# A change to a kernel

A Trainium2 kernel in raw Bass. Each change is traced through the code before it is run; then its result is given, and at the end why.

## The inputs

From the reference program:

~~~python
D_MODEL = 1024
BATCH = 1
SEQ = 512
DEPTH = 2
DEC_BATCH = 8
DEC_SEQ = 4
PAST_LEN = 1024
PAGE_SIZE = 128
N_ATTN_LAYERS = (DEPTH + 1) // 2
N_CONV_LAYERS = DEPTH // 2
A_WIDTH = D_MODEL // 2
HD_A = 64
H_A = A_WIDTH // (2 * HD_A)
DK_A = 2 * HD_A
DV_A = 2 * HD_A
B_WIDTH = D_MODEL - A_WIDTH
CONV_B_WIDTH = 31
C_WIDTH = D_MODEL
CONV_C_WIDTH = 3
IN_EVEN = 3 * A_WIDTH + 2 * B_WIDTH
N_GROUPS = 4
EXPERTS_PER_GROUP = 8
N_EXPERTS = N_GROUPS * EXPERTS_PER_GROUP
TOP_K_IN_GROUP = 2
F_EXPERT = 512
MOE_BLOCK = 128
Q_BLOCK = 128
ALIBI_MAX = 8.0
EPS = 1e-6
NEG_BIG = -1e30
kernel_name = 'hybrid_diffattn_conformer_shortconv_hmoe_step'
~~~

The reference program's inputs, by name, type and shape:

~~~text
x_prompt: float32 [1, 512, 1024]
x_sample: float32 [8, 4, 1024]
cache_k: float32 [1, 80, 128, 4, 128]
cache_v: float32 [1, 80, 128, 4, 128]
state_conv_b: float32 [1, 8, 30, 512]
state_conv_c: float32 [1, 8, 2, 1024]
page_table: int32 [8, 8]
c_prompt: float32 [1, 1024]
c_sample: float32 [8, 1024]
norm_mix_g: float32 [2, 1024]
norm_ffn_g: float32 [2, 1024]
w_ada: float32 [2, 1024, 6144]
b_ada: float32 [2, 6144]
w_in_a: float32 [1, 1024, 2560]
q_norm_g: float32 [1, 2, 64]
k_norm_g: float32 [1, 2, 64]
lam_q1: float32 [1, 64]
lam_k1: float32 [1, 64]
lam_q2: float32 [1, 64]
lam_k2: float32 [1, 64]
subln_g: float32 [1, 128]
convb_w: float32 [1, 31, 1, 512]
convb_b: float32 [1, 512]
convb_ln_g: float32 [1, 512]
convb_ln_b: float32 [1, 512]
w_out_a: float32 [1, 1024, 1024]
w_in_c: float32 [1, 1024, 3072]
convc_w: float32 [1, 3, 1, 1024]
w_out_c: float32 [1, 1024, 1024]
w_group: float32 [2, 1024, 4]
b_group: float32 [2, 4]
w_router: float32 [2, 1024, 32]
b_router: float32 [2, 32]
w_gate_up: float32 [2, 32, 1024, 1024]
w_down: float32 [2, 32, 512, 1024]
~~~

## The kernel

This version passes the check below. Parts that the changes do not touch are left out, as marked.

~~~python
from contextlib import ExitStack
import numpy as np
import concourse.bass as bass
from concourse import mybir
F32 = mybir.dt.float32
I32 = mybir.dt.int32
ALU = mybir.AluOpType
ACT = mybir.ActivationFunctionType
AX = mybir.AxisListType.X
P = 128
D = 1024
KD = D // P
TP, NSEQ, TS = 512, 8, 4
NS = NSEQ * TS
T = TP + NS
NT = TP // P + 1
LS = NT - 1
H, HD = 4, 64
PAST, PAGE = 1024, 128
NPG = PAST // PAGE
BW = 31
# ... lines 22 to 34 stand in the diff
NR = E + G
MODS = 6
SLOT = 4096
NSLOT = 6
NRING = 9
C_ID, C_ONE, C_UP, C_I32, C_I32M, C_GRPM, C_I32N, C_ROW, C_FAR, C_PASS, C_EPS, C_SUM, NC = (
# ... lines 41 to 43 left out
def constants():
    c = np.zeros((P, NC), np.float32)
    p = np.arange(P)
    turn = np.arange(E)
# ... lines 48 to 50 left out
    c[:, C_I32:C_I32 + E] = np.arange(E)
    c[:, C_I32M:C_I32M + E] = np.arange(E) - 99
    c[:, C_GRPM:C_GRPM + E] = np.arange(E) // EG - 99
# ... lines 54 to 60 stand in the diff
    return c
def slot_numbers():
    return np.tile(np.arange(NB * CAP, dtype=np.float32), (P, 1))
# ... lines 64 to 68 left out
def sample_bias():
# ... lines 70 to 75 left out
    for g in range(2):
        dist = t[:, None] - (key % TS)[None, :]
        new.append(np.where((key[None, :] // TS == 4 * g + b[:, None]) & (dist >= 0), slope[:, None] * dist, -BIG))
    to = np.arange(64)
    own = (to // 16 == b[:, None]) & (to // 4 % 4 == h[:, None]) & (to % 4 == t[:, None])
# ... lines 81 to 107 stand in the diff
            return ctx.enter_context(nc.sbuf_tensor(name, shape, dt))
        def sem(name):
            return ctx.enter_context(nc.semaphore(name))
        ring = sb("ring", [P, NSLOT, SLOT])
        X = sb("X", [P, NT, D])
        M_ = sb("M", [P, M_W + W_N])
# ... lines 114 to 116 left out
        C = sb("C", [P, NC])
        modT = sb("modT", [P, 2 * MODS * KD, 9])
        scT = sb("scT", [P, 4, KD, 9])
# ... lines 120 to 131 left out
        ps = ctx.enter_context(nc.psum_tensor("ps", [P, 8, 512], F32))
        x_dram = nc.dram_tensor("x_rows", (XR, D), F32).ap()
        ident, ones, upper = C[:, C_ID:C_ID + P], C[:, C_ONE:C_ONE + P], C[:, C_UP:C_UP + P]
# ... lines 135 to 141 left out
        def w(at, *dims, rows=P, of=W, base=0):
            v = of[0:rows, base + at:base + at + int(np.prod(dims))]
            if len(dims) == 1:
                return v
            n = "abcd"[:len(dims)]
            return v.rearrange(f"p ({' '.join(n)}) -> p {' '.join(n)}", **dict(zip(n, dims)))
# ... lines 148 to 157 left out
        KT = hflat[:, H * T:2 * H * T].rearrange("p (h t) -> p h t", h=H)
        sq = hflat[:, 2 * H * T:2 * H * T + 512]
        zT = hflat[:, 0:KD * T].rearrange("p (c t) -> p c t", c=KD)
# ... lines 161 to 168 stand in the diff
            return ring[:, s, :] if s < NSLOT else M_[:, M_SLOT[s - NSLOT]:M_SLOT[s - NSLOT] + SLOT]
        tflat = hT[:, :, :].rearrange("p c t -> p (c t)")
        in_turn = (LS,) + tuple(range(LS))
# ... lines 172 to 179 left out
        def store_rows(eng, at, y, done_sem, parts=2):
            r, n = P // parts, D // parts
            for z in range(parts):
                eng.dma_start(x_dram[at, n * z:n * z + n], y[r * z:r * z + r, :]).then_inc(done_sem, 16)
# ... lines 184 to 191 left out
        def mod(l, m):
            return modT[:, MODS * KD * l + KD * m:MODS * KD * l + KD * m + KD, :]
        slot_in = [sem(f"slot_in{s}") for s in range(NRING)]
        v_in = [sem(f"v_in{j}") for j in range(2)]
        phase_end = sem("phase_end")
        S = {n: sem(n) for n in (
# ... lines 198 to 202 left out
            "on_sq on_mm on_root on_ok ln_mm ln_x ln_sq ln_root ln_n out_dma "
            "bch_mm cg_ok z_ok vs_in vs_tr vs_ok vo_tr vo_ok dve carried rows_set pad_set c_in misc_in route_in").split()}
# ... lines 205 to 221 stand in the diff
            return steps.index((c, k)) + 1
# ... lines 223 to 232 left out
        base_in = [in0, in1]
        def linker(eng, name):
            n = [0]
            def link(ins):
                n[0] += 1
                ins.then_inc(S[name], 1)
                eng.wait_ge(S[name], n[0])
            return link
        def meet(eng, k):
            eng.drain().then_inc(phase_end, 1)
# ... lines 243 to 250 stand in the diff
                with eng.Fori(0, ways[0]) as i:
                    at = first + i * int(np.prod(ways[1:]))
                    with eng.If(passes > at):
# ... lines 254 to 257 left out
                    eng.nop()
            with eng.If(passes > 1):
                before = eng.value_load(tab[l][0:1, 1, bass.ds(e, 1)], min_val=0, max_val=XTRA - 1)
# ... lines 261 to 275 stand in the diff
        @block.sync
        def _(sp):
            def load(s, src):
                sp.dma_start(ring[:, s, :].rearrange("p (k n) -> p k n", k=KD), src).then_inc(slot_in[s], 16)
# ... lines 280 to 286 left out
            for s, col in enumerate((3, 4, 0, 1, 2)):
                if s >= 2:
                    sp.wait_ge(S["ada_mm"], s - 1)
# ... lines 290 to 309 left out
            for n in range(ADA0 + 1, ADA):
                if n < ADA0 + 4:
                    sp.wait_ge(S["tok_mm"], NT * (n - ADA0))
                else:
                    sp.wait_ge(S["ada_mm"], n - 3)
                ada_load(n)
            sp.wait_ge(S["ada_mm"], ADA - 3)
            load(5, wouta[:, :, 0:512])
            sp.wait_ge(S["ada_mm"], ADA)
            load(4, wouta[:, :, 512:1024])
            for n in range(2, NSEQ):
                sp.wait_ge(S["sp_kt"], 8 * (n - 1))
                cache(n % 2, n, ck)
            for n in (6, 7):
# ... lines 324 to 330 stand in the diff
                    sp.dma_start(slot(3 * j + k).rearrange("p (k n) -> p k n", k=4), src).then_inc(
                        slot_in[3 * j + k], 16)
                for s in range(NSLOT):
                    if l == 0 and s < 4:
                        sp.wait_ge(S["sp_ov"], (6, 7, 5, 8)[s])
                    elif l == 0:
                        layer_wait(sp, 0, "wo_mm", NT if s == 5 else 2 * NT)
                    elif s < 2:
                        layer_wait(sp, 1, "wo_mm", NT * (s + 1))
                    else:
                        sp.wait_ge(S["bch_mm"], 4 * (s // 3 + 1))
# ... lines 342 to 351 stand in the diff
                        sp.wait_ge(M[name], done(l, n))
                        part(e, i % 3, k)
                with sp.Fori(0, 2) as q:
# ... lines 355 to 358 left out
            def slots_done(l, n):
                for k, name in enumerate(("g0_mm", "gu_mm", "down_mm")):
                    sp.wait_ge(M[name], done(l, n))
# ... lines 362 to 377 left out
        def _(pe):
            mm, tr = nc.tensor.matmul, nc.tensor.transpose
# ... lines 380 to 383 left out
            pe.sem_inc(F["products"], 4)
# ... lines 385 to 430 left out
            def norm_transposes(l):
# ... lines 432 to 439 left out
                for c in range(KD):
                    x = tr(ps[:, 4, NS * c:NS * c + NS], Hb[0:NS, LS, P * c:P * c + P], ident[0:NS, 0:NS])
# ... lines 442 to 459 stand in the diff
                    for i in range(NT):
                        u = n * NT + i
                        if i == LS - 1:
# ... lines 463 to 702 left out
            mm(ps[:, 4, 0:H * NS], ones, sq[:, 0:H * NS], start=True, stop=True).then_inc(S["on_mm"], 1)
            pe.wait_ge(S["on_root"], H + 1)
            h_spreads(0)
            layer_wait(pe, 0, "bc_ev", 4)
            spread(0, 3, mod(0, 2), 0).then_inc(L["gate_mm"], 1)
            meet(pe, 5)
            layer_wait(pe, 0, "gate_ev", 4)
            out_proj(0, hT, (5, 4), (in0[5], in0[4]))
            def ffn(l, k0):
                layer_wait(pe, l, "wo_mul", 2 * NT)
                def logits(i):
                    layer_wait(pe, l, "ev2a", min(2 * i + 2, 2 * LS + 1))
# ... lines 715 to 721 left out
                for i in range(LS):
                    layer_wait(pe, l, "h_ok", i + 1)
# ... lines 724 to 731 left out
                layer_wait(pe, l, "h_ok", NT)
# ... lines 733 to 735 left out
                logits(LS - 1)
                logits(LS)
                layer_wait(pe, l, "r_ok", 1)
# ... lines 739 to 843 stand in the diff
            h_spreads(1)
# ... lines 845 to 886 left out
            for c in range(KD):
                tr(ps[0:2, c // 4, P * (c % 4):P * (c % 4) + P], vK[:, c, :], ident)
            for c in range(KD):
                x = tr(ps[0:NS, 2 + c // 4, P * (c % 4):P * (c % 4) + P], vN[:, c, :], ident)
            x.then_inc(S["vo_tr"], 1)
            spread(1, 3, mod(1, 2), 4).then_inc(L["gate_mm"], 1)
            pe.wait_ge(S["vo_ok"], 4)
            out_proj(1, zT, (0, 1), (in1[0], in1[1]))
            ffn(1, 8)
        @block.scalar
        def _(act):
            fn = nc.scalar.activation
            def copy(out, src, **k):
                return fn(out, src, ACT.Copy, **k)
            def ld(dst, src, name="params_in"):
# ... lines 902 to 909 stand in the diff
            ld(C[:, :], a["consts"], "c_in")
            act.dma_start(X[:, 0:4, :], a["x_prompt"][0].rearrange("(i p) d -> p i d", p=P)).then_inc(S["x_in"], 16)
            act.dma_start(X[0:NS, LS, :], a["x_sample"].rearrange("s t d -> (s t) d")).then_inc(S["x_in"], 16)
# ... lines 913 to 922 left out
            fn(W[0:9, W_C:W_C + D], W[0:9, W_C:W_C + D], ACT.Silu).then_inc(S["c_ev"], 1)
# ... lines 924 to 969 left out
            def gates(l, name, to=w(W_G, D), to_s=w(W_GS, D, rows=NS), b=4):
                layer_wait(act, l, name + "_mm", 1)
                for z in range(2):
                    copy(to[:, 512 * z:512 * z + 512], ps[:, b + z, :]).then_inc(L[name + "_ev"], 1)
                    copy(to_s[:, 512 * z:512 * z + 512], ps[0:NS, b + 2 + z, :]).then_inc(L[name + "_ev"], 1)
# ... lines 975 to 1125 left out
            fn(sq[:, 0:H * NS].rearrange("p (h t) -> p h t", h=H), hT[:, 0:H, TP:T], ACT.Square).then_inc(S["on_sq"], 1)
            act.wait_ge(S["on_mm"], H + 1)
            root(w(W_RN, H * NS), ps[:, 4, 0:H * NS], 2 * HD).then_inc(S["on_root"], 1)
            h_rows(0)
# ... lines 1130 to 1137 stand in the diff
                    r = rows(i)
                    layer_wait(act, l, "wo_add", NT + i + 1)
                    fn(w(W_SC, D, rows=r), X[0:r, i, :], ACT.Square, accum_out=st[0:r, i:i + 1]).then_inc(L["rms2_sum"], 1)
                    layer_wait(act, l, "rms2_sum", i + 1)
                    root(st[0:r, 8 + i:9 + i], st[0:r, i:i + 1], D).then_inc(L["rms2_root"], 1)
                for i in range(LS):
                    for z in range(2):
                        layer_wait(act, l, "tr2", 2 * i + z + 1)
                        copy(hT[:, 4 * z:4 * z + 4, toks(i)], bank(2 * (i % 2) + z, 4, P)).then_inc(L["ev2a"], 1)
                layer_wait(act, l, "tr2", 2 * LS + 1)
                copy(hT[:, :, TP:T], bank(4, KD, NS)).then_inc(L["ev2a"], 1)
# ... lines 1149 to 1198 stand in the diff
                ya = y_pair(i, 0)
                fn(ya, ya, ACT.Copy, scale=wts[0:rows(i), 0, i:i + 1]).then_inc(L["y_w1"], 1)
            def norm_tile(j):
                i, r = in_turn[j], rows(in_turn[j])
                layer_wait(act, 0, "y_add", j + 1)
                fn(Hb[0:r, i, :], X[0:r, i, :], ACT.Square, accum_out=st[0:r, i:i + 1]).then_inc(L["rms1_sum"], 1)
# ... lines 1205 to 1212 stand in the diff
                if j + 1 < NT:
                    combine(0, j + 1)
                norm_tile(j)
            act.dma_start(w(W_ST, D, rows=16), a["state_conv_c"][0].rearrange("s t c -> (s t) c")).then_inc(S["vs_in"], 16)
            for c in range(0, KD, 2):
                layer_wait(act, 1, "tr1", c + 2)
                fn(hT[:, c, 0:TP], ps[:, c, :], ACT.Identity, scale=scT[:, 1, c, 0:1],
                   bias=mod(1, 0)[:, c, 0:1]).then_inc(L["ev1a"], 1)
# ... lines 1221 to 1251 left out
        def _(dve):
# ... lines 1253 to 1255 left out
            def b3(x, n):
                return x.unsqueeze(len(x.shape)).to_broadcast(list(x.shape) + [n])
# ... lines 1258 to 1306 left out
            def conv_step(n):
# ... lines 1308 to 1310 left out
                to = V[:, c if c < 3 else LS, :] if k % 2 else cv[:, c, 0:TP]
# ... lines 1312 to 1451 left out
            def gather(i):
                n = order_v[i]
                dve.wait_ge(S["sp_ot"], i + 1)
                v.tensor_copy(hT[:, 0:H, TP + TS * n:TP + TS * n + TS], bank(3, H, TS)).then_inc(
# ... lines 1456 to 1467 left out
            shares(1)
# ... lines 1469 to 1479 stand in the diff
                link(v.reciprocal(st[0:r, 16 + i:17 + i], st[0:r, 8 + i:9 + i]))
# ... lines 1481 to 1484 left out
                tt(hv, hv, w(W_BP if i < LS else W_BS, D, rows=r), ALU.add).then_inc(L["h_ok"], 1)
# ... lines 1486 to 1488 left out
            link(v.reciprocal(rn, rn))
            stt(out=hT[:, 0:H, TP:T], in0=hT[:, 0:H, TP:T], scalar=subg, in1=rn, op0=ALU.mult, op1=ALU.mult).then_inc(
                S["on_ok"], 1)
            layer_wait(dve, 0, "bc_mm", 1)
            repeat(mod(0, 2))
            meet(dve, 5)
            def out_mul(l):
                layer_wait(dve, l, "gate_ev", 4)
                for u in range(2 * NT):
# ... lines 1498 to 1501 left out
                    tt(w(W_YB, 2, 512, rows=rows(i))[:, u % 2, :], ps[0:rows(i), u % 4, :],
                       w((W_G if i < LS else W_GS) + 512 * z, 512, rows=rows(i)), ALU.mult).then_inc(L["wo_mul"], 1)
                    if l == 0 and u > NT:
                        h_tile(l, u - NT - 1)
            out_mul(0)
            def ffn(l, k0):
                for i in range(LS if l == 0 else 0, NT):
                    h_tile(l, i)
                repeat(mod(l, 5))
                lg = w(R_LG, NT, NR)
                me, cc, t1, m2, pr = (w(x, NT, E) for x in (R_ME, R_CC, R_T, R_M2, R_PR))
                hot, mh = w(R_HOT, 2, NT, E), w(R_MH, 2, NT, E)
                cum = w(R_CUM, NT + 1, E)
                ex, pa, pb = (w(R_EX + 48 * n, 48) for n in range(3))
# ... lines 1516 to 1552 left out
                v.tensor_copy(st[:, 86:87], st[:, 80:81]).then_inc(L["r_dif"], 1)
# ... lines 1554 to 1570 left out
                v.tensor_copy(idx[:, :, :].rearrange("p k i -> p (k i)"), st[:, 24:24 + 2 * NT]).then_inc(L["idx_ok"], 1)
                link(ts(tab[l][:, 0, :], ex[0:1, 16:48], 1.0, None, ALU.add))
                link(tt(late[:, 0:1], late[:, 0:1], pa[:, 47:48], ALU.add))
                v.tensor_copy(tab[l][:, 1, :], bef[0:1, :]).then_inc(L["bounds"], 1)
                layer_wait(dve, l, "r_exp", 1)
# ... lines 1576 to 1579 left out
                link(tt(w2, w1, st[:, 76:81], ALU.mult))
# ... lines 1581 to 1622 stand in the diff
                layer_wait(dve, 1, "rms1_root", j + 1)
# ... lines 1624 to 1628 left out
            for j in range(NT):
# ... lines 1630 to 1632 left out
                if j == 1:
# ... lines 1634 to 1636 left out
                    tt(hs, hs, b3(mod(1, 0)[:, :, 1:9], TS), ALU.add).then_inc(L["ev1d"], 1)
# ... lines 1638 to 1647 left out
            for c in range(KD):
# ... lines 1649 to 1658 left out
                for k in (1, 2):
                    link(stt(out=y3[:, 0:TP], in0=vp[:, k:k + TP], scalar=ccw[:, k, c:c + 1], in1=y3[:, 0:TP],
                             op0=ALU.mult, op1=ALU.add))
                    link(stt(out=y3s, in0=vS[:, c, :, k:k + TS], scalar=ccw[:, k, c:c + 1], in1=y3s,
                             op0=ALU.mult, op1=ALU.add))
                link(tt(zT[:, c, 0:TP], y3[:, 0:TP], ps[:, b, :], ALU.mult))
                tt(zT[:, c, TP:T], y3[:, TP:T], smp_done[c // 4][:, c % 4, 0, :], ALU.mult).then_inc(S["z_ok"], 1)
            meet(dve, 7)
            repeat(mod(1, 2))
            out_mul(1)
            ffn(1, 8)
            for j in range(NT):
                combine(1, j)
        @block.gpsimd
        def _(pool):
            g = nc.gpsimd
            meet(pool, 0)
            for u in range(2 * NT):
# ... lines 1677 to 1680 left out
                g.tensor_tensor(rv, rv, qkg[0:r, u // NT:u // NT + 1, :].to_broadcast([r, H, P]), ALU.mult).then_inc(
# ... lines 1682 to 1721 left out
            def ffn(l, k0):
                layer_wait(pool, l, "h_ok", NT)
                layer_wait(pool, l, "idx_ok", 1)
                for i in range(NT):
                    for k in range(2):
                        g.indirect_dma_start(out=x_dram, out_offset=bass.IndirectOffsetOnAxis(
                            ap=idx[0:rows(i), k, i:i + 1], axis=0), in_=Hb[0:rows(i), i, :], in_offset=None,
                            bounds_check=XR - 1, oob_is_err=False).then_inc(L["disp"], 16)
# ... lines 1730 to 1744 stand in the diff
                carry(pool)
                for i in in_turn:
                    for k in range(2):
                        g.indirect_dma_start(out=y_pair(i, k), out_offset=None, in_=x_dram,
                                             in_offset=bass.IndirectOffsetOnAxis(ap=idx[0:rows(i), k, i:i + 1], axis=0),
                                             bounds_check=XR - 1, oob_is_err=False).then_inc(y_in[i], 16)
# ... lines 1751 to 1768 left out
    given.update(consts=constants(), prompt_bias=prompt_bias(), sample_bias=sample_bias(), slot_numbers=slot_numbers())
# ... lines 1770 to 1777 left out
~~~

## The check

Each version is built for the chip and then run in the instruction-level simulator with its race detector on. The run must end, and the outputs must be finite and agree with the reference within bounds. A version can fail by a data race, a semaphore race, a deadlock, NaN or inf, wrong values, a read of memory that it has not written, or a refusal by the build. The simulator fills memory that was never written with NaN and refuses most reads of bytes that still belong to an earlier tile. The race detector takes semaphore waits and drains, with what follows from them, as order. Queue order serves between TensorE's matmuls and transposes, except in the row-tile case below; on another engine it does not order a compute instruction's write after an earlier compute instruction's read, whatever the distance. It also counts as data races, when nothing orders them, two engines on one PSUM bank and 32-partition quadrant, reads included; two matmuls from different row tiles of one tiling mode into one bank and quadrant; and two Pool instructions in which different Q7 cores both read or both write the same 16 partitions, the cores being counted from each operand's start partition. A wait on an engine's compute instruction covers its earlier compute instructions. Most reads of SBUF or PSUM bytes last written under another tensor's name are refused, padding included.

## Change 1, to the kernel above

~~~diff
--- before.py
+++ after.py
@@ -22,13 +22,14 @@
 PAD = BW - 1
 E, G, EG = 32, 4, 8
 FE = 512
-CAP = 64
+CAP = 32
 XC = 32
 NB = 1 + 16
 assert CAP + XC * (NB - 1) >= T
-PAIRS = E // 2
+GROUPS = -(-E // 3)
+NEAR = (E + 1) * CAP
 XTRA = 2 * (2 * T // XC)
-XR = -(-(E * CAP + (XTRA + NB - 1) * XC) // P) * P
+XR = -(-(NEAR + (XTRA + NB - 1) * XC) // P) * P
 BIG = 1e30
 EPS = 1e-6
 LAM_INIT = 0.2
@@ -54,7 +55,7 @@
     tok = p[:, None] + P * np.arange(NT)
     c[:, C_I32N:C_I32N + NT * E] = np.where(tok[:, :, None] < T, expert_of(turn) - 99, -1).reshape(P, -1)
     c[:, C_ROW:C_ROW + E] = CAP * turn
-    c[:, C_FAR:C_FAR + E] = E * CAP - CAP - CAP * turn
+    c[:, C_FAR:C_FAR + E] = NEAR - CAP - CAP * turn
     c[:, C_PASS:C_PASS + NB - 1] = CAP + XC * np.arange(NB - 1)
     c[:, C_EPS] = EPS
     c[:, C_SUM:C_SUM + 32] = (p[:, None] % 32) == np.arange(32)
@@ -81,27 +82,28 @@
     return np.concatenate([past] + new + [own & (m[:, None] == k) for k in range(2)], 1).astype(np.float32)
 W_PRM, W_C, W_LAM = 0, 512, 1536
 W_U, W_US, W_CV, W_V, W_RAW, W_SG = 0, 2168, 3256, 5432, 7992, 9528
-W_N = W_SG + T
+W_N = 10240
+assert W_SG + T <= W_N
 W_PT, W_E = W_RAW, W_CV
 W_QB, W_S, W_KT, W_PS, W_OS, W_CM = 1216, 2240, 3296, 7992, 8568, 9592
 W_RN = W_US
 W_VP, W_CG, W_Y3, W_VS, W_VK, W_VN, W_ST = 0, 514, 1602, 2146, 2530, 2546, 3072
 W_AP, W_BP, W_AS, W_BS = 4096, 5120, 6144, 7168
 R_LG, R_ME, R_HOT, R_CC, R_CUM, R_T, R_M2, R_PR, R_MH, R_TH, R_EX = (
-    2048, 2232, 2392, 2712, 2872, 3064, 3224, 3384, 3544, 3864, 4376)
+    4096, 4280, 4440, 4760, 4920, 5112, 5272, 5432, 5592, 5912, 6424)
 assert R_TH + E * (NB - 1) <= R_EX
 M_HB, M_HT, M_W = 0, NT * D, NT * D + KD * T
-M_XG, M_XT, M_Y = M_HB, M_HB + 1024, M_HB + 4096
-M_HH, M_HHT, M_XT2, M_HH2, M_HHT2, M_Y2, M_END = M_HT, M_HT + 512, M_HT + 1024, M_HT + 1280, M_HT + 1408, M_HT + 1536, M_HT + 1792
-M_SLOT = (M_END + SLOT, M_END + 2 * SLOT, M_END)
-W_G2, T_G2S = 8704, 3072
+M_XG, M_XT, M_Y, M_HH, M_HHT, M_XT2, M_HH2, M_HHT2, M_Y2 = (
+    M_HB + np.array([0, 1024, 1792, 2560, 2944, 3328, 3584, 3712, 3840])).tolist()
+M_SLOT = (M_HT, M_HT + SLOT, M_HT + 2 * SLOT)
+W_G2, W_G2S = 8960, 7936
+M_RB = M_HT + 3328
 W_ROW = 2048
 W_AR = W_US + 512
 W_G, W_YB, W_SC, W_GS = 0, 1024, 2048, 8192
-W_RA, W_RB = 9760, 8448
-assert W_RA + KD * NS <= W_N and W_RB + KD * NS <= W_G2 and R_EX + 6 * 48 <= W_BP
-assert M_W + W_G2 + D <= M_SLOT[1] + SLOT <= M_W + W_RA and M_SLOT[1] <= M_W + W_G2 and M_W + R_EX + 6 * 48 <= M_SLOT[1]
-assert M_SLOT[2] <= M_HT + T_G2S and M_HT + T_G2S + D <= M_W
+W_RA, W_RB = 9984, 8448
+assert W_RA + KD * NS <= W_N and W_G2 + D <= W_RA and W_G2S + D <= W_G2 and M_Y2 + 256 <= M_HB + LS * D
+assert M_SLOT[2] + SLOT <= M_W + W_G2S and M_SLOT[2] <= M_W + R_LG and M_SLOT[1] >= M_HT + KD * T - D
 def hybrid_step(nc, a, o):
     with ExitStack() as ctx:
         def sb(name, shape, dt=F32):
@@ -161,8 +163,9 @@
         vS, vK, vN = w(W_VS, KD, NSEQ, 2 + TS), w(W_VK, KD, 2), w(W_VN, KD, NS)
         def m(at, *dims):
             return w(at - M_W, *dims, of=M_, base=M_W)
-        xg, xT = m(M_XG, D), m(M_XT, 3, KD, P)
-        hh, hhT, yh = m(M_HH, 2, 256), m(M_HHT, 2, 2, P), m(M_Y, 2, 512)
+        xg, xT = m(M_XG, D)[0:3 * CAP], m(M_XT, KD, 3 * CAP)
+        hh, hhT, yh = m(M_HH, 3, P), m(M_HHT, 3, 4, CAP), m(M_Y, 3, 256)
+        rep_b = (w(W_RB, KD, NS), m(M_RB, KD, NS))
         xg2, xT2 = X[XC:2 * XC, LS, :], m(M_XT2, KD, XC)
         hh2, hhT2, yh2 = m(M_HH2, P), m(M_HHT2, 4, XC), m(M_Y2, 256)
         def slot(s):
@@ -205,17 +208,17 @@
         per_layer = dict(rms1_sum=NT, rms1_root=1, rms1_inv=1, rms2_sum=NT, rms2_root=NT, xn_a=2, xn_d=3, tr1=KD + 1,
                          ev1a=4, ev1d=5, gate_mm=1, gate_ev=4, wo_mm=2 * NT, wo_mul=2 * NT, wo_add=2 * NT, bc_mm=1,
                          bc_ev=8, rep_ok=4, h_ok=NT, disp=32 * NT, tr2=2 * LS + 1, ev2a=2 * LS + 1, lg_mm=1,
-                         r_dif=1, r_exp=1, r_ok=1, cnt_mm=1, idx_ok=1, bounds=1, gate2_mm=2,
+                         r_dif=1, r_exp=1, r_ok=1, cnt_mm=1, idx_ok=1, bounds=1, gate2_mm=1,
                          gate2_ev=4, y_w1=NT, y_add=NT)
         L = {n: sem(n) for n in per_layer}
         def layer_wait(eng, l, name, n):
             eng.wait_ge(L[name], per_layer[name] * l + n)
         M = {n: sem("m_" + n) for n in "xt_mm xa_ok xd_ok g0_mm gu_mm silu_ok h_ok ht_mm ht_ok down_mm y_ok".split()}
         x_in = sem("x_rows_in")
-        y_out = [sem(f"y_rows_out{j}") for j in range(2)]
+        y_out = [sem(f"y_rows_out{j}") for j in range(3)]
         y_in = [sem(f"y_pair_in{i}") for i in range(NT)]
         F = {n: sem("f_" + n) for n in "gathered products act dve stored".split()}
-        AHEAD = 2
+        AHEAD = 3
         steps = [(c, k) for c in range(4) for k in range(BW + 1)]
         WITH_U, WITH_QK = 18, 8
         def conv_done(c, k):
@@ -243,8 +246,10 @@
             eng.wait_ge(phase_end, 4 * (k + 1))
         def done(l, n):
             return n + (E * l + AHEAD + 1)
-        def pdone(l, p):
-            return p + (PAIRS * l + AHEAD + 1)
+        def gdone(l, q):
+            return q + (GROUPS * l + AHEAD + 1)
+        def stored(l, j):
+            return 64 * len(range(j, E, 3)) * l + 64
         def further(eng, l, e, one_pass, ways=(4, 4)):
             passes = eng.value_load(tab[l][0:1, 0, bass.ds(e, 1)], min_val=1, max_val=NB)
             def some(ways, first, before):
@@ -261,15 +266,12 @@
                 some(ways, 1, before)
                 eng.nop()
             eng.nop()
-        def each_expert(eng, step, between=lambda: None):
-            with eng.Fori(0, E // 6) as q:
-                for i in range(0, 6, 2):
-                    p = 3 * q + i // 2
-                    step(6 * q + i, 0, p, i // 2, (i % 3, 2 * q + i // 3), first=True)
-                    step(6 * q + i + 1, 1, p, i // 2, ((i + 1) % 3, 2 * q + (i + 1) // 3), nxt=((i // 2 + 1) % 3, p + 1))
-            between()
-            step(E - 2, 0, PAIRS - 1, 0, (0, E // 3))
-            step(E - 1, 1, PAIRS - 1, 0, (1, E // 3))
+        def each_expert(eng, step):
+            with eng.Fori(0, E // 3) as q:
+                for j in range(3):
+                    step(3 * q + j, j, q, more=True)
+            for j in range(E % 3):
+                step(E - E % 3 + j, j, E // 3)
         def carry(eng):
             eng.sem_inc(S["carried"], 1)
         block = ctx.enter_context(nc.Block())
@@ -324,7 +326,7 @@
                 sp.wait_ge(S["sp_kt"], 8 * (n + 1))
                 cache(n % 2, n, cvd)
             def experts(l):
-                gu = a["w_gate_up"][l].rearrange("e (k p) n -> e p k n", p=P)
+                gu = a["w_gate_up"][l].rearrange("e (p k) n -> e p k n", p=P)
                 dn = a["w_down"][l].rearrange("e (k p) n -> e p k n", p=P)
                 def part(e, j, k):
                     src = gu[e, :, 4 * k:4 * k + 4, :] if k < 2 else dn[e, :, :, :]
@@ -342,10 +344,10 @@
                     part(EG * (s // 3), s // 3, s % 3)
                 layer_wait(sp, l, "h_ok", NT)
                 layer_wait(sp, l, "lg_mm", 1)
+                part(2 * EG, 2, 0)
                 part(2 * EG, 2, 1)
+                layer_wait(sp, l, "bounds", 1)
                 part(2 * EG, 2, 2)
-                layer_wait(sp, l, "bounds", 1)
-                part(2 * EG, 2, 0)
                 def step(q, i):
                     n, e = 12 * q + i, EG * ((i + 3) % G) + 3 * q + (i + 3) // G
                     for k, name in enumerate(("g0_mm", "gu_mm", "down_mm")):
@@ -442,18 +444,18 @@
                 x.then_inc(L["tr1"], 1)
                 layer_wait(pe, l, "ev1a", 4)
                 layer_wait(pe, l, "ev1d", 5)
-            def spread(l, n, src, b0, at=W_RA):
+            def spread(l, n, src, b0, rep=w(W_RA, KD, NS)):
                 for c in range(KD):
                     mm(ps[:, b0 + c // 4, P * (c % 4):P * (c % 4) + P], src[:, c, 0:1].to_broadcast([P, P]), ident,
                        start=True, stop=True)
                 layer_wait(pe, l, "rep_ok", n)
                 for c in range(KD):
-                    x = mm(ps[0:NS, b0 + 2 + c // 4, P * (c % 4):P * (c % 4) + P], w(at, KD, NS)[:, c, :], ident,
+                    x = mm(ps[0:NS, b0 + 2 + c // 4, P * (c % 4):P * (c % 4) + P], rep[:, c, :], ident,
                            start=True, stop=True)
                 return x
             def h_spreads(l):
                 spread(l, 1, scT[:, 2 + l, :, :], 0)
-                spread(l, 2, mod(l, 3), 4, W_RB).then_inc(L["bc_mm"], 1)
+                spread(l, 2, mod(l, 3), 4, rep_b[l]).then_inc(L["bc_mm"], 1)
             def out_proj(l, yT, slots, arrived):
                 for n, s in enumerate(slots):
                     pe.wait_ge(slot_in[s], arrived[n])
@@ -739,105 +741,82 @@
                 mm(ps[:, 6, 0:E * NT + E], ones, w(R_CUM, E * NT + E), start=True, stop=False, skip_group_check=True)
                 mm(ps[:, 6, 0:E * NT], upper, w(R_CC, E * NT), start=False, stop=True, skip_group_check=True).then_inc(
                     L["cnt_mm"], 1)
+                spread(l, 4, mod(l, 5), 0).then_inc(L["gate2_mm"], 1)
                 meet(pe, k0)
-                def gate_up(xt, j, group, half, signal):
+                def gate_up(xt, j, half):
                     for k in range(4 * half, 4 * half + 4):
-                        at = slot(3 * group + half)[:, D * (k % 4):D * (k % 4) + D].rearrange("p (g f) -> p g f", g=2)
-                        for z in range(2):
-                            x = mm(ps[CAP * z:CAP * z + CAP, 2 + j, :], xt[:, k, :], at[:, :, 256 * z:256 * z + 256],
+                        at = slot(3 * j + half)[:, D * (k % 4):D * (k % 4) + D].rearrange("p (g f) -> p g f", g=2)
+                        for z in range(4):
+                            x = mm(ps[CAP * z:CAP * z + CAP, 2 + j, 0:256], xt[:, k, :], at[:, :, P * z:P * z + P],
                                    start=(k == 0), stop=(k == KD - 1))
-                    x.then_inc(signal, 1)
-                def h_turns(src, j, signal):
-                    for k in range(2):
-                        x = tr(ps[:, 4 + 3 * j, P * k:P * k + P], src[:, P * k:P * k + P], ident)
-                    x.then_inc(signal, 1)
-                def down(ht, j, group, signal):
+                    return x
+                def h_turn(src, j):
+                    return tr(ps[:, 2 + j, 256:256 + P], src, ident)
+                def down(ht, j):
                     for k in range(FE // P):
-                        for z in range(2):
-                            at = D * k + 512 * z
-                            x = mm(ps[CAP * z:CAP * z + CAP, 5 + j, :], ht[:, k % 2, CAP * (k // 2):CAP * (k // 2) + CAP],
-                                   slot(3 * group + 2)[:, at:at + 512], start=(k == 0), stop=(k == FE // P - 1))
-                    x.then_inc(signal, 1)
-                def pair_turns(lane, p):
-                    pe.wait_ge(x_in, p * 16 + (16 * PAIRS * l + 16))
-                    pe.wait_ge(M["xa_ok"], pdone(l, p - 1))
-                    pe.wait_ge(M["xd_ok"], pdone(l, p - 1))
+                        for z in range(4):
+                            at = D * k + 256 * z
+                            x = mm(ps[CAP * z:CAP * z + CAP, 5 + j, 0:256], ht[:, k, :], slot(3 * j + 2)[:, at:at + 256],
+                                   start=(k == 0), stop=(k == FE // P - 1))
+                    return x
+                def group_turns(q):
+                    pe.wait_ge(x_in, q * 16 + (16 * GROUPS * l + 16))
+                    pe.wait_ge(M["xa_ok"], gdone(l, q - 1))
+                    pe.wait_ge(M["xd_ok"], gdone(l, q - 1))
                     carry(pe)
+                    n = 3 * CAP
                     for k in range(KD):
-                        x = tr(ps[:, k // 4, P * (k % 4):P * (k % 4) + P], xg[:, P * k:P * k + P], ident)
+                        x = tr(ps[:, k // 4, n * (k % 4):n * (k % 4) + n], xg[:, k:D:KD], ident[0:n, 0:n])
                     x.then_inc(M["xt_mm"], 1)
-                def step(n, j, p, lane, home, first=False, nxt=None):
-                    group, turn = home
+                def step(n, j, q, more=False):
                     def landed(k):
-                        pe.wait_ge(slot_in[3 * group + k], turn * 16 + (base_in[l][3 * group + k] + 16))
+                        pe.wait_ge(slot_in[3 * j + k], q * 16 + (base_in[l][3 * j + k] + 16))
                     def one_pass(c):
                         pe.wait_ge(F["gathered"], c * 16)
-                        pe.wait_ge(M["xa_ok"], pdone(l, p))
+                        pe.wait_ge(M["y_ok"], done(l, n - 3))
                         carry(pe)
                         for k in range(KD):
-                            x = tr(ps[:, 0, XC * k:XC * k + XC], xg2[:, P * k:P * k + P], ident[XC:2 * XC, XC:2 * XC])
+                            x = tr(ps[:, 5 + j, 256 + XC * k:256 + XC * k + XC], xg2[:, k:D:KD],
+                                   ident[XC:2 * XC, XC:2 * XC])
                         x.then_inc(F["products"], 1)
                         pe.wait_ge(F["dve"], c * 4 - 3)
-                        pe.wait_ge(M["h_ok"], done(l, n - 2))
+                        pe.wait_ge(M["h_ok"], done(l, n - 3))
                         for half in range(2):
                             landed(half)
                             carry(pe)
-                            for k in range(4 * half, 4 * half + 4):
-                                at = slot(3 * group + half)[:, D * (k % 4):D * (k % 4) + D].rearrange("p (g f) -> p g f", g=2)
-                                for z in range(4):
-                                    x = mm(ps[XC * z:XC * z + XC, 2 + j, 0:256], xT2[:, k, :], at[:, :, P * z:P * z + P],
-                                           start=(k == 0), stop=(k == KD - 1))
+                            x = gate_up(xT2, j, half)
                         x.then_inc(F["products"], 1)
                         pe.wait_ge(F["dve"], c * 4 - 2)
-                        pe.wait_ge(M["ht_ok"], done(l, n - 2))
-                        tr(ps[:, 4 + 3 * j, 0:P], hh2, ident).then_inc(F["products"], 1)
+                        pe.wait_ge(M["ht_ok"], done(l, n - 3))
+                        h_turn(hh2, j).then_inc(F["products"], 1)
                         pe.wait_ge(F["dve"], c * 4 - 1)
-                        pe.wait_ge(M["y_ok"], done(l, n - 2))
                         landed(2)
-                        for k in range(4):
-                            for z in range(4):
-                                at = D * k + 256 * z
-                                x = mm(ps[XC * z:XC * z + XC, 5 + j, 0:256], hhT2[:, k, :],
-                                       slot(3 * group + 2)[:, at:at + 256], start=(k == 0), stop=(k == 3))
-                        x.then_inc(F["products"], 1)
+                        down(hhT2, j).then_inc(F["products"], 1)
                     further(pe, l, n, one_pass, ways=(2, 2, 2, 2))
-                    pe.wait_ge(M["xa_ok"], pdone(l, p))
-                    pe.wait_ge(M["xd_ok"], pdone(l, p))
-                    pe.wait_ge(M["h_ok"], done(l, n - 2))
-                    xt = xT[:, lane, :, CAP * j:CAP * j + CAP]
+                    if j == 0:
+                        pe.wait_ge(M["xa_ok"], gdone(l, q))
+                        pe.wait_ge(M["xd_ok"], gdone(l, q))
+                    pe.wait_ge(M["h_ok"], done(l, n - 3))
+                    xt = xT[:, :, CAP * j:CAP * j + CAP]
                     landed(0)
                     carry(pe)
-                    gate_up(xt, j, group, 0, M["g0_mm"])
+                    gate_up(xt, j, 0).then_inc(M["g0_mm"], 1)
                     landed(1)
                     carry(pe)
-                    gate_up(xt, j, group, 1, M["gu_mm"])
-                    if nxt is not None:
-                        pair_turns(*nxt)
+                    gate_up(xt, j, 1).then_inc(M["gu_mm"], 1)
+                    if more and j == 2:
+                        group_turns(q + 1)
                     pe.wait_ge(M["h_ok"], done(l, n))
-                    pe.wait_ge(M["ht_ok"], done(l, n - 2))
+                    pe.wait_ge(M["ht_ok"], done(l, n - 3))
                     carry(pe)
-                    h_turns(hh[:, j, :], j, M["ht_mm"])
+                    h_turn(hh[:, j, :], j).then_inc(M["ht_mm"], 1)
                     landed(2)
                     pe.wait_ge(M["ht_ok"], done(l, n))
-                    pe.wait_ge(M["y_ok"], done(l, n - 2))
+                    pe.wait_ge(M["y_ok"], done(l, n - 3))
                     carry(pe)
-                    down(hhT[:, j], j, group, M["down_mm"])
-                def second_gate():
-                    pe.wait_ge(M["xa_ok"], pdone(l, PAIRS - 1))
-                    pe.wait_ge(M["xd_ok"], pdone(l, PAIRS - 1))
-                    for c in range(KD):
-                        x = mm(ps[:, c // 4, P * (c % 4):P * (c % 4) + P], mod(l, 5)[:, c, 0:1].to_broadcast([P, P]), ident,
-                               start=True, stop=True)
-                    x.then_inc(L["gate2_mm"], 1)
-                    layer_wait(pe, l, "rep_ok", 4)
-                    layer_wait(pe, l, "gate2_ev", 2)
-                    for c in range(KD):
-                        x = mm(ps[0:NS, c // 4, P * (c % 4):P * (c % 4) + P], w(W_RA, KD, NS)[:, c, :], ident,
-                               start=True, stop=True)
-                    x.then_inc(L["gate2_mm"], 1)
-                    layer_wait(pe, l, "gate2_ev", 4)
-                pair_turns(0, 0)
-                each_expert(pe, step, second_gate)
+                    down(hhT[:, j], j).then_inc(M["down_mm"], 1)
+                group_turns(0)
+                each_expert(pe, step)
             ffn(0, 6)
             for n in ("h_ok", "ht_ok", "y_ok"):
                 pe.wait_ge(M[n], done(0, E - 1))
@@ -902,8 +881,8 @@
                 act.dma_start(dst, src).then_inc(S[name], 16)
             for n in ("xa_ok", "silu_ok", "y_ok"):
                 act.sem_inc(M[n], AHEAD)
-            for j in range(2):
-                act.sem_inc(y_out[j], 32)
+            for j in range(3):
+                act.sem_inc(y_out[j], 64)
             act.sem_inc(F["stored"], 64)
             ld(W[0:1, W_C:W_C + D], a["c_prompt"], "c_in")
             ld(W[1:9, W_C:W_C + D], a["c_sample"], "c_in")
@@ -1130,8 +1109,8 @@
             gates(0, "gate", b=0)
             meet(act, 5)
             def ffn(l, k0):
-                def rows_in(p):
-                    act.dma_start(xg, x_dram[bass.ds(P * p, P), :]).then_inc(x_in, 16)
+                def rows_in(q):
+                    act.dma_start(xg, x_dram[bass.ds(3 * CAP * q, 3 * CAP), :]).then_inc(x_in, 16)
                 for n in range(2):
                     sample_row(SMP_WO[l] + n, 4 + n, smp_rows_wo[n])
                 for i in range(NT):
@@ -1149,50 +1128,44 @@
                 layer_wait(act, l, "r_dif", 1)
                 fn(st[:, 56:76], st[:, 56:76], ACT.Exp)
                 fn(st[:, 76:81], st[:, 76:81], ACT.Exp).then_inc(L["r_exp"], 1)
+                gates(l, "gate2", w(W_G2, D), w(W_G2S, D, rows=NS), 0)
                 layer_wait(act, l, "disp", 32 * NT)
                 rows_in(0)
                 meet(act, k0)
                 def flat(x):
                     return x.rearrange("p a b -> p (a b)")
-                def pair_turned(lane, p):
-                    act.wait_ge(M["xt_mm"], pdone(l, p))
-                    act.wait_ge(M["gu_mm"], done(l, 2 * p - 3))
+                def group_turned(q):
+                    act.wait_ge(M["xt_mm"], gdone(l, q))
+                    act.wait_ge(M["gu_mm"], done(l, 3 * q - 1))
                     carry(act)
-                    copy(flat(xT[:, lane, 0:4, :]), ps[:, 0, :]).then_inc(M["xa_ok"], 1)
-                def step(n, j, p, lane, home, first=False, nxt=None):
+                    copy(flat(xT[:, 0:4, :]), ps[:, 0, 0:12 * CAP]).then_inc(M["xa_ok"], 1)
+                def step(n, j, q, more=False):
                     def one_pass(c):
                         act.wait_ge(F["products"], c * 4 + 2)
                         carry(act)
                         fn(hh2, ps[:, 2 + j, 0:P], ACT.Silu).then_inc(F["act"], 1)
                         act.wait_ge(F["dve"], c * 4)
                         carry(act)
-                        store_rows(act, bass.ds(c * XC + (E * CAP - XC), XC), yh2, F["stored"], 4)
-                    if first:
+                        store_rows(act, bass.ds(c * XC + (NEAR - XC), XC), yh2, F["stored"], 4)
+                    if more and j == 0:
                         carry(act)
-                        rows_in(p + 1)
+                        rows_in(q + 1)
                     further(act, l, n, one_pass)
                     act.wait_ge(M["gu_mm"], done(l, n))
-                    act.wait_ge(M["ht_mm"], done(l, n - 2))
+                    act.wait_ge(M["ht_mm"], done(l, n - 3))
                     carry(act)
-                    fn(hh[:, j, :], ps[:, 2 + j, 0:256], ACT.Silu).then_inc(M["silu_ok"], 1)
-                    if nxt is not None:
-                        pair_turned(*nxt)
+                    fn(hh[:, j, :], ps[:, 2 + j, 0:P], ACT.Silu).then_inc(M["silu_ok"], 1)
+                    if more and j == 2:
+                        group_turned(q + 1)
                     act.wait_ge(M["down_mm"], done(l, n))
-                    act.wait_ge(y_out[j], p * 32 + (32 * PAIRS * l + 32))
+                    act.wait_ge(y_out[j], q * 64 + stored(l, j))
                     carry(act)
-                    copy(yh[:, j, :], ps[:, 5 + j, :]).then_inc(M["y_ok"], 1)
+                    copy(yh[:, j, :], ps[:, 5 + j, 0:256]).then_inc(M["y_ok"], 1)
                     act.wait_ge(M["y_ok"], done(l, n))
                     carry(act)
-                    store_rows(act, bass.ds(CAP * n, CAP), yh[:, j, :], y_out[j])
-                def second_gate():
-                    for z in range(2):
-                        layer_wait(act, l, "gate2_mm", 1)
-                        copy(w(W_G2 + 512 * z, 512), ps[:, z, :]).then_inc(L["gate2_ev"], 1)
-                    for z in range(2):
-                        layer_wait(act, l, "gate2_mm", 2)
-                        copy(tflat[0:NS, T_G2S + 512 * z:T_G2S + 512 * z + 512], ps[0:NS, z, :]).then_inc(L["gate2_ev"], 1)
-                pair_turned(0, 0)
-                each_expert(act, step, second_gate)
+                    store_rows(act, bass.ds(CAP * n, CAP), yh[:, j, :], y_out[j], 4)
+                group_turned(0)
+                each_expert(act, step)
             def combine(l, j):
                 i = in_turn[j]
                 act.wait_ge(y_in[i], 32 * (l + 1))
@@ -1205,8 +1178,8 @@
                 layer_wait(act, 1, "rms1_sum", j + 1)
                 root(st[0:r, 8 + i:9 + i], st[0:r, i:i + 1], D).then_inc(L["rms1_root"], 1)
             ffn(0, 6)
-            for j in range(2):
-                act.wait_ge(y_out[j], 32 * PAIRS + 32)
+            for j in range(3):
+                act.wait_ge(y_out[j], stored(1, j))
             h_rows(1)
             combine(0, 0)
             for j in range(NT):
@@ -1469,11 +1442,11 @@
             for i in range(3, NSEQ):
                 gather(i)
             meet(dve, 4)
-            def repeat(src, at=W_RA):
-                v.tensor_copy(w(at, KD, NSEQ, TS), b3(src[:, :, 1:9], TS)).then_inc(L["rep_ok"], 1)
+            def repeat(src, to=w(W_RA, KD, NS)):
+                v.tensor_copy(to.rearrange("p c (s t) -> p c s t", t=TS), b3(src[:, :, 1:9], TS)).then_inc(L["rep_ok"], 1)
             def h_repeats(l):
                 repeat(scT[:, 2 + l, :, :])
-                repeat(mod(l, 3), W_RB)
+                repeat(mod(l, 3), rep_b[l])
             def h_tile(l, i):
                 r = rows(i)
                 layer_wait(dve, l, "rms2_root", i + 1)
@@ -1581,42 +1554,42 @@
                 meet(dve, k0)
                 def flat(x):
                     return x.rearrange("p a b -> p (a b)")
-                def pair_turned(lane, p):
-                    dve.wait_ge(M["xt_mm"], pdone(l, p))
-                    dve.wait_ge(M["gu_mm"], done(l, 2 * p - 3))
+                def group_turned(q):
+                    dve.wait_ge(M["xt_mm"], gdone(l, q))
+                    dve.wait_ge(M["gu_mm"], done(l, 3 * q - 1))
                     carry(dve)
-                    v.tensor_copy(flat(xT[:, lane, 4:8, :]), ps[:, 1, :]).then_inc(M["xd_ok"], 1)
-                def step(n, j, p, lane, home, first=False, nxt=None):
+                    v.tensor_copy(flat(xT[:, 4:8, :]), ps[:, 1, 0:12 * CAP]).then_inc(M["xd_ok"], 1)
+                def step(n, j, q, more=False):
                     def one_pass(c):
                         dve.wait_ge(F["products"], c * 4 + 1)
                         carry(dve)
-                        v.tensor_copy(flat(xT2), ps[:, 0, 0:KD * XC]).then_inc(F["dve"], 1)
+                        v.tensor_copy(flat(xT2), ps[:, 5 + j, 256:256 + KD * XC]).then_inc(F["dve"], 1)
                         dve.wait_ge(F["act"], c)
                         carry(dve)
                         tt(hh2, hh2, ps[:, 2 + j, P:2 * P], ALU.mult).then_inc(F["dve"], 1)
                         dve.wait_ge(F["products"], c * 4 + 3)
-                        v.tensor_copy(flat(hhT2), ps[:, 4 + 3 * j, 0:P]).then_inc(F["dve"], 1)
+                        v.tensor_copy(flat(hhT2), ps[:, 2 + j, 256:256 + P]).then_inc(F["dve"], 1)
                         dve.wait_ge(F["products"], c * 4 + 4)
                         dve.wait_ge(F["stored"], c * 64)
                         carry(dve)
                         v.tensor_copy(yh2, ps[:, 5 + j, 0:256]).then_inc(F["dve"], 1)
                     further(dve, l, n, one_pass)
                     dve.wait_ge(M["silu_ok"], done(l, n))
-                    tt(hh[:, j, :], hh[:, j, :], ps[:, 2 + j, 256:512], ALU.mult).then_inc(M["h_ok"], 1)
-                    if nxt is not None:
-                        pair_turned(*nxt)
+                    tt(hh[:, j, :], hh[:, j, :], ps[:, 2 + j, P:2 * P], ALU.mult).then_inc(M["h_ok"], 1)
+                    if more and j == 2:
+                        group_turned(q + 1)
                     dve.wait_ge(M["ht_mm"], done(l, n))
-                    dve.wait_ge(M["down_mm"], done(l, n - 2))
+                    dve.wait_ge(M["down_mm"], done(l, n - 3))
                     carry(dve)
-                    v.tensor_copy(flat(hhT[:, j]), ps[:, 4 + 3 * j, 0:256]).then_inc(M["ht_ok"], 1)
-                pair_turned(0, 0)
+                    v.tensor_copy(flat(hhT[:, j]), ps[:, 2 + j, 256:256 + P]).then_inc(M["ht_ok"], 1)
+                group_turned(0)
                 each_expert(dve, step)
             def combine(l, j):
                 i, r = in_turn[j], rows(in_turn[j])
                 ya, yb, xv = y_pair(i, 0), y_pair(i, 1), X[0:rows(in_turn[j]), in_turn[j], :]
                 layer_wait(dve, l, "y_w1", j + 1)
                 link(stt(out=ya, in0=yb, scalar=wts[0:r, 1, i:i + 1], in1=ya, op0=ALU.mult, op1=ALU.add))
-                link(tt(ya, ya, w(W_G2, D) if i < LS else tflat[0:NS, T_G2S:T_G2S + D], ALU.mult))
+                link(tt(ya, ya, w(W_G2, D) if i < LS else w(W_G2S, D, rows=NS), ALU.mult))
                 tt(xv, xv, ya, ALU.add).then_inc(L["y_add"], 1)
             def norm_tile(j):
                 i, r = in_turn[j], rows(in_turn[j])
@@ -1730,15 +1703,15 @@
                 layer_wait(pool, l, "disp", 32 * NT)
                 layer_wait(pool, l, "bounds", 1)
                 meet(pool, k0)
-                def step(n, j, p, lane, home, first=False, nxt=None):
+                def step(n, j, q, more=False):
                     def one_pass(c):
                         pool.wait_ge(F["products"], c * 4 - 3)
                         carry(pool)
-                        pool.dma_start(xg2, x_dram[bass.ds(c * XC + (E * CAP - XC), XC), :]).then_inc(F["gathered"], 16)
+                        pool.dma_start(xg2, x_dram[bass.ds(c * XC + (NEAR - XC), XC), :]).then_inc(F["gathered"], 16)
                     further(pool, l, n, one_pass)
                 each_expert(pool, step)
-                for j in range(2):
-                    pool.wait_ge(y_out[j], 32 * PAIRS * (l + 1) + 32)
+                for j in range(3):
+                    pool.wait_ge(y_out[j], stored(l + 1, j))
                 before = pool.value_load(tab[l][0:1, 1, E - 1:E], min_val=0, max_val=XTRA - 1)
                 passes = pool.value_load(tab[l][0:1, 0, E - 1:E], min_val=1, max_val=NB)
                 pool.wait_ge(F["stored"], (before + passes) * 64)
~~~

### Trace

1. The hunks in order.
- CAP goes 64 to 32. PAIRS becomes GROUPS = 11, NEAR = 33*32 = 1056, and XR is recomputed.
- C_FAR uses NEAR.
- W_N, the R_* offsets, M_X*/M_H*, M_SLOT, W_G2, W_G2S, M_RB and W_RA move.
- xg, xT, hh, hhT and yh are reshaped, and rep_b is added.
- gate2_mm becomes 1, there are three y_out semaphores, AHEAD = 3, gdone and stored are new, and each_expert is rewritten.
- SP: gate-up layout is `(p k)`, and parts 0 and 1 of slot group 2 load before `bounds`.
- PE: spread takes rep, the second gate moves before `meet(pe, k0)`, and banks 2+j and 5+j serve three lanes.
- ACT: `gates(l, "gate2", w(W_G2, D), w(W_G2S, D, rows=NS), 0)` is added, stores go in four parts, and rows are fetched per group.
- DVE: repeat, the group copies and the combine operand change. Pool: NEAR and stored.

2. Rows. XTRA = 2*(1088//32) = 68, so XR = 1056 + 84*32 = 3744, rounded up to 3840. Group q reads rows 96q to 96q+95; the last, q = 10, reads 960 to 1055, below NEAR. Overflow pass c = 1 starts at row 1056, since NEAR-XC+32 = 1056. C_FAR matches. Rows 1024 to 1055 belong to no expert. The lines that initialise x_dram are left out, so nothing is concluded about them.

3. Does the strided transpose agree with the weights? `xg[:, k:D:KD]` puts feature 8p+k on partition p, and `e (p k) n -> e p k n` puts weight row 8p+k at (p, k). Both halves use the same k. xg2 uses the same stride. The contraction is correct.

4. Semaphore counts. done(0,n) = n+4. At n = 0 the reuse wait done(0,-3) is 1, met by the initial 3; n = 3 waits for 4, which is expert 0's increment. gdone(0,0) = 4, and PE waits for 3 before group 0. stored(0,j) = 64: at n = 0 y_out[0] needs 64, the seed; at q = 1 it needs 128, the seed plus 4*16. Lanes have 11, 11 and 10 experts, so stored(1,2) = 704, equal to 64 + 640. The last steps, n = 30 and 31, use j = 0 and 1 with q = 10, and more=False suppresses a twelfth group. x_in totals 11*16. Do the engines block one another at j = 2? PE writes group q+1 after gu_mm of n; ACT and DVE then copy it and wait for xt_mm and gu_mm 3q+2, both already signalled. No cycle appears.

5. PSUM. Gate-up occupies columns 0:256 of bank 2+j, and the transpose takes 256:384. PE starts that transpose only after h_ok(n), so Silu (ACT) and the multiply (DVE) have finished reading that bank. Before the next gate-up there, h_ok is only for n-3, but h_turn(n-3) was followed by PE waiting ht_ok(n-3) before down, so DVE has left the bank. Bank 5+j: down waits y_ok(n-3), and one_pass waits for it before its transposes into columns 256:512. DVE reads xT2 there before F["dve"] lets PE continue. Closed.

6. Slots in M_. M_HT = 5120 and M_W = 9472. Slot 6 is 5120..9216, slot 7 is 9216..13312 (W 0..3840), and slot 8 is 13312..17408 (W 3840..7936). Slots 6 and 7 load after `layer_wait(sp, l, "h_ok", NT)` and lg_mm. The logits are the last readers of hT, and W_G, W_YB and W_SC are consumed before the last h_ok. Slot 8 covers R_LG 4096 to R_EX+288 = 6712 and waits for bounds. DVE lines 1554 to 1570 and 1576 to 1579 are partly left out, so later reads of R_ data are not all visible; no fault is shown.

7. Scratch on M_HB: xg 0..1024, xT 1024..1792, yh 1792..2560, hh 2560..2944, hhT 2944..3328, xT2 3328..3584, hh2 3584..3712, hhT2 3712..3840, yh2 3840..4096. They are disjoint, and `rows_in(0)` follows all of disp, which closes the overlay of Hb.

8. M_RB is 8448..8704, inside slot 6. For layer 1 it is written after the layer-0 experts: DVE waited ht_mm for expert 31, later on PE than the slot-6 reads of expert 29. PE reads it in h_spreads(1), ahead of the tr1 signals that let hT be rewritten. Why W_RB is abandoned for layer 1 is visible: W_RB 8448..8704 lies in W_G2S 7936..8960, still live then.

9. What else touches W_G2S while it is live? W_AP 4096, W_BP 5120, W_AS 6144, W_BS 7168. The printed read is `w(W_BP if i < LS else W_BS, D, rows=r)`, so BS spans 7168..8192 on 32 rows. W_G2S spans 7936..8960 on the same 32 rows. The overlap is 7936..8192, 256 columns. The asserts bound G2S against W_G2 and slot 8, not against W_BS. The old gate lived in tflat at T_G2S and W_G2 began at 8704, clear of 8192.

10. Does the overlap matter in layer 0's ffn? gate2 is written on ACT after waiting r_dif, which DVE raises after every h_tile read of BS. That direction closes.

11. And into layer 1? ACT's order is `ffn(0, 6)`, the waits on y_out, `h_rows(1)`, then `combine(0, 0)`. The body of h_rows is left out, but bc_ev is 8 per layer, h_spreads fills banks 0 to 7 (A and B, prompt and sample, two halves each), and h_tile reads BS, so these rows are what h_rows fills. Layer 1's h_tile needs layer 1's rows, and no other printed call supplies them. Hence h_rows(1) overwrites columns 0..255 of the layer-0 sample gate.

12. The read comes later: `link(tt(ya, ya, w(W_G2, D) if i < LS else w(W_G2S, D, rows=NS), ALU.mult))`. in_turn[0] = LS, so the sample tile is the first combined. DVE waits y_w1, which ACT raises in combine(0,0) after h_rows(1). That wait covers ACT's earlier writes, so this is an ordered read of finite but wrong data and not a race. Sample rows 0..31, features 0..255 receive the next layer's B row instead of mod(0,5), and X carries this into layer 1.

13. Forecast: counts, banks and slots hold on the printed lines. The certain fault is W_G2S against W_BS, met on every schedule at the layer-0 combine of the sample tile. The values remain finite, so the comparison with the reference should be what fails. The remaining doubt is the left-out h_rows body and the hidden R_ region lines.

Verdict before the run: it gives wrong values (chance of passing: 10 in 100).

### Result

The version failed with a data race.

~~~text
PsumBankConflict: PSUM bank conflict (core 0): PE WRITE(ps) and the earlier DVE READ(ps) both use PSUM bank 5, partitions 0-31, and nothing orders them: the earlier instruction is DVE instruction #589 and engine PE is only synchronized with DVE instructions through #588.
Prior Instruction I-10189 : DVE TensorCopy out=[dt.float32@M_set+3840:[[19712, 128], [1, 256]]] in=[dt.float32@ps_set+2560:[[4096, 128], [1, 256]]]  update:S[f_dve]++1
Current Instruction I-3873 :  PE Matmult out=[dt.float32@ps_set+2816:[[4096, 128], [1, 32]]] in=[dt.float32@C_set+24128:[[753, 32], [1, 32]], dt.float32@X_set+167936:[[5120, 32], [8, 128]]] start_tensor_calc=True stop_tensor_calc=True is_transpose=True tile_size=(32, 128) tile_position=(32, 0) 
~~~

## Trying a fix

The message names DVE's copy from `ps` column 2560, bank 5 columns 0:256, into M 3840, which is `M_Y2`: the fourth DVE step of an overflow pass in lane 0. PE's transpose at 2816, bank 5 column 256, opens the next pass. The change moved these transposes from bank 0 to `5 + j`. Their waits, `gathered` and `y_ok`, do not cover the previous pass's `yh2` read; `c * 4 - 3` comes after them. Step 5 missed this order between passes. With the transposes kept in bank `5 + j`, the repair must order that read first. `F["stored"]` at `c * 64` does: ACT issues the store after waiting for the copy. Its seed keeps the first value positive.

The sample gate of steps 9 to 12 is mended too: on the printed order, `h_rows(1)` likely overwrites it before DVE reads it.

~~~diff
--- before.py
+++ after.py
@@ -774,4 +774,5 @@
                     def one_pass(c):
                         pe.wait_ge(F["gathered"], c * 16)
+                        pe.wait_ge(F["stored"], c * 64)
                         pe.wait_ge(M["y_ok"], done(l, n - 3))
                         carry(pe)
@@ -1181,6 +1182,7 @@
             for j in range(3):
                 act.wait_ge(y_out[j], stored(1, j))
+            combine(0, 0)
+            layer_wait(act, 0, "y_add", 1)
             h_rows(1)
-            combine(0, 0)
             for j in range(NT):
                 if j + 1 < NT:
~~~

Pass c on PE now follows the store of pass c-1, hence DVE's read of bank 5+j. That store needs nothing later from PE, so no cycle arises. `h_rows(1)` now follows the only read of `W_G2S` in layer 0. The new order would deadlock only if left-out DVE lines await the layer-1 rows before the first combine, which is unlikely. Hidden placements of `y_pair` and `M_RB` remain the main doubt. Chance of passing: 72 in 100.

The patched version passed the check.

The run confirms that PE no longer writes the bank beside the `yh2` read; the patched version was not run on a chip. The order is stronger than needed: PE awaits a landed store, where a wait for the copy would do. The seed does not keep the wait positive: `c` starts at 1, and the seed meets it. `M_RB` is printed, as `M_HT + 3328`, so of the two placements named as hidden only that of `y_pair` is left out. Moving `h_rows(1)` guesses at a left-out body and was not tested alone; `W_BS` still overlaps `W_G2S`, with no assert.

## Why change 1 failed

The rule comes from the message: two engines touching one PSUM bank and quadrant need an order, whatever the columns. Before the change the pass transposes wrote bank 0, behind `xa_ok`; bank 5+j was next written by the pass's last products, after `F["dve"]` at 4c-1 of their own pass, which covers the previous `yh2` copy.

The PSUM page of the Trainium skill says a TensorE write beside a VectorE read on one bank and quadrant raises `PSUM_COLLISION`, disjoint columns included, so on a chip the two can collide when they overlap in time, and the read can return wrong data (not run).

The trace in hindsight. Step 5 went wrong. It says "DVE reads xT2 there before F["dve"] lets PE continue. Closed." It checked `y_ok` and the new upper-half read, and missed DVE's pending `yh2` read of the pass before. Tabulating PE's waits, 4c-3 to 4c-1, against four DVE increments over passes c and c+1 would have shown 4c unawaited before the next transposes. Step 13's claim that the banks hold falls with it.

The second fault, steps 9 to 12, is arithmetically sound: `W_BS` covers 7168..8192 and `W_G2S` starts at 7936, a 256-column overlap. It is likely real, but no run showed it and `h_rows` is not printed, so "certain" in step 13 is too strong. The patched version orders the sample tile's read before `h_rows(1)`. Step 13's forecast that the comparison with the reference would be what fails was wrong: the race detector stopped the run at the unordered pair.

To carry over. When a change moves a product into the unused half of a PSUM bank, list every engine's access to that bank, on the quadrants the product writes, across two successive passes, and find the wait covering the last access by each other engine. Disjoint columns do not separate engines; disjoint 32-partition quadrants do.
